# A change to a kernel

A Trainium2 kernel in raw Bass for eight cores. Each change is traced through the code before it is run; then its result is given, and at the end why.

## The inputs

From the reference program:

~~~python
D_MODEL = 1024
BATCH = 8
SEQ = 2048
DEPTH = 1
DEC_BATCH = 16
DEC_SEQ = 16
PAST_LEN = 2048
CHUNK = 64
RET_HEADS = 4
RET_DK = 128
RET_DV = 128
RET_THETA = 10000.0
RET_W = RET_HEADS * RET_DV
SWA_HEADS = 8
SWA_KV_HEADS = 2
SWA_HD = 64
SWA_REP = SWA_HEADS // SWA_KV_HEADS
SWA_WINDOW = 128
SWA_NB = SWA_WINDOW // CHUNK
SWA_ROT_DIM = SWA_HD // 4
SWA_THETA = 500000.0
SWA_W = SWA_HEADS * SWA_HD
MIX_W = RET_W + SWA_W
D_FF = 4 * D_MODEL
PROJ_SPLITS = (RET_HEADS * RET_DK, RET_HEADS * RET_DK, RET_W, RET_W, SWA_W, SWA_KV_HEADS * SWA_HD, SWA_KV_HEADS * SWA_HD)
PROJ_OFFSETS = tuple(int(o) for o in np.cumsum(PROJ_SPLITS)[:-1])
PROJ_W = int(sum(PROJ_SPLITS))
ALPHA = (2.0 * DEPTH) ** 0.25
BETA = (8.0 * DEPTH) ** -0.25
LN_EPS = 1e-5
GN_EPS = 1e-5
NEG_INF = -1e30
def setup_inputs(seed: int = 0) -> dict:
    key = jax.random.key(seed)
    ks = jax.random.split(key, 16)
    win = min(SWA_WINDOW, PAST_LEN)
    f32 = jnp.float32
    return {
        "x_prompt": jax.random.normal(ks[0], (BATCH, SEQ, D_MODEL), f32),
        "x_sample": jax.random.normal(ks[1], (DEC_BATCH, DEC_SEQ, D_MODEL), f32),
        "cache_swa_k": jax.random.normal(ks[2], (DEPTH, DEC_BATCH, win, SWA_KV_HEADS, SWA_HD), f32),
        "cache_swa_v": jax.random.normal(ks[3], (DEPTH, DEC_BATCH, win, SWA_KV_HEADS, SWA_HD), f32),
        "state_ret": 0.5 * jax.random.normal(ks[4], (DEPTH, DEC_BATCH, RET_HEADS, RET_DK, RET_DV), f32),
        "w_in": jax.random.normal(ks[5], (DEPTH, D_MODEL, PROJ_W), f32) * D_MODEL ** -0.5,
        "ret_gn_w": 1.0 + 0.02 * jax.random.normal(ks[6], (DEPTH, RET_W), f32),
        "swa_sinks": 0.5 * jax.random.normal(ks[7], (DEPTH, SWA_HEADS), f32),
        "w_out": jax.random.normal(ks[8], (DEPTH, MIX_W, D_MODEL), f32) * (MIX_W ** -0.5) * BETA,
        "ln1_w": 1.0 + 0.02 * jax.random.normal(ks[9], (DEPTH, D_MODEL), f32),
        "ln1_b": 0.02 * jax.random.normal(ks[10], (DEPTH, D_MODEL), f32),
        "w_up": jax.random.normal(ks[11], (DEPTH, D_MODEL, D_FF), f32) * D_MODEL ** -0.5,
        "w_down": jax.random.normal(ks[12], (DEPTH, D_FF, D_MODEL), f32) * (D_FF ** -0.5) * BETA,
        "ln2_w": 1.0 + 0.02 * jax.random.normal(ks[13], (DEPTH, D_MODEL), f32),
        "ln2_b": 0.02 * jax.random.normal(ks[14], (DEPTH, D_MODEL), f32),
    }
~~~

## The kernel

This version passes the check below. Parts that the changes do not touch are left out, as marked.

~~~python
import contextlib
import numpy as np
import concourse.bass as bass
import concourse.mybir as mybir
from concourse.bass_utils import run_bass_kernel_spmd
F32 = mybir.dt.float32
BF16 = mybir.dt.bfloat16
AF = mybir.ActivationFunctionType
ALU = mybir.AluOpType
AX = mybir.AxisListType
D = 1024
SEQ = 2048
NTP = 16
NT = 17
# ... lines 15 to 73 left out
NS = NT
def tile_of(s):
    return NTP if s == 0 else s - 1
def rows_of(t):
    return 64 if t == NTP else 128
def chunk_index(s, cc):
    return 0 if s == 0 else 2 * s - 1 + cc
def chunks_of(s):
    return (0,) if s == 0 else (0, 1)
def key_chunks(s, cc):
# ... lines 84 to 91 stand in the diff
DN0 = [0]
# ... lines 93 to 101 stand in the diff
def y_index(t, u=None):
    return [x for v in range(15, 20) for x in parts(v)].index(t)
def build_nc():
    nc = bass.Bass("TRN2", target_bir_lowering=False)
    def din(name, shape):
        return nc.dram_tensor(name, list(shape), F32, kind="ExternalInput").ap()
    def dout(name, shape):
        return nc.dram_tensor(name, list(shape), F32, kind="ExternalOutput").ap()
    xp = din("xp", [SEQ, D])
# ... lines 111 to 129 left out
    y_p = dout("y_p", [SEQ, D])
    y_s = dout("y_s", [2, 16, D])
# ... lines 132 to 138 left out
    with es:
        def sem(name):
            return es.enter_context(nc.semaphore(name))
# ... lines 142 to 148 left out
        WB = sb("WB", [128, 8192], BF16)
        Wo = WB[:, :].rearrange("p (k e) -> p k e", k=8)
        yacc = sb("yacc", [128, NT, D], F32)
        lnw_b = sb("lnw_b", [128, D], F32)
        lnb_b = sb("lnb_b", [128, D], F32)
# ... lines 154 to 158 left out
        lmv4 = sb("lmv4", [128, 4, 2], F32)
# ... lines 160 to 164 left out
        PB = [es.enter_context(nc.psum_tensor("pb%d" % i, [128, 512], F32)) for i in range(8)]
# ... lines 166 to 175 left out
        xb = [sb1("xb%d" % i, [128, D], BF16) for i in range(2)]
# ... lines 177 to 195 left out
        S = sb1("S", [128, 4, 128], F32)
# ... lines 197 to 201 left out
        on = sb1("on", [128, 512], F32)
# ... lines 203 to 230 left out
        x1T += [sb("x1T%d" % b, [128, 8, BCOL[b]], BF16) for b in range(2, 5)]
# ... lines 232 to 234 left out
        lrs4 = sb("lrs4", [128, 4], F32)
        mrs4 = sb("mrs4", [128, 4], F32)
        nmr4 = sb("nmr4", [128, 4], F32)
        d_ctab, d_cms, d_id, d_gn, d_ln1, d_ln2, d_sink, d_xc = (sem(n) for n in ("d_ctab", "d_cms", "d_id", "d_gn", "d_ln1", "d_ln2", "d_sink", "d_xc"))
        d_win = {n: sem("d_win_" + n) for n in GROUPS}
# ... lines 240 to 247 stand in the diff
        d_wdn = [[sem("d_wdn%d_%d" % (i, k)) for k in range(4)] for i in range(2)]
        d_x1T = pair("d_x1T")
        (g_xs0, g_init, g_sink, g_q, g_k, g_S, g_lve, g_lrs0, g_lrs, g_lnw, g_x1, g_ts, g_gve, g_grs, g_mix, g_qtm0, g_qtm, g_kS,
         g_os, g_hT, g_e1, g_e2, g_e3, g_rs2, g_w2) = (sem(n) for n in (
             "g_xs0", "g_init", "g_sink", "g_q", "g_k", "g_S", "g_lve", "g_lrs0", "g_lrs", "g_lnw", "g_x1", "g_ts", "g_gve", "g_grs",
# ... lines 253 to 260 stand in the diff
             "v_rq", "v_rk", "v_sr", "v_sq", "v_sk", "v_skf", "v_mx", "v_nm", "v_den", "v_rden", "v_pvn", "v_tr", "v_mask", "v_S", "v_gst",
             "v_gmv", "v_gate", "v_gn", "v_oadd", "v_lst", "v_lmv", "v_lst2", "v_st2", "v_w2", "v_yadd", "v_y"))
        s_ph2 = sem("s_ph2")
        BANK = {"sq": 0, "skv": 1, "q": 2, "k": 0, "v": 1, "g": 2}
# ... lines 265 to 270 stand in the diff
        def n_qkT(s):
            return 16 * (s // 2) if s % 2 == 0 else 16 * (s // 2 + 1)
        def n_PT(s, cc):
            return 16 * (s + 1 if cc == 0 else s)
        def wup(bi, i):
            if bi == 0:
                p = WA[:, i * 2048:(i + 1) * 2048]
            elif i < 3:
                p = WA[:, 16384 + i * 2048:16384 + (i + 1) * 2048]
            else:
                p = wsp[:, :]
            return p.rearrange("p (k e) -> p k e", k=8)
        def wdn(bi, fc):
# ... lines 284 to 289 stand in the diff
            return 4 + n % 4
        def rows_y(t):
            return slice(64, 96) if t == NTP else slice(0, 128)
        def tensor_program(pe):
            def proj(s, name):
# ... lines 295 to 298 left out
                for kc in range(8):
                    ins = pe.matmul(PB[BANK[name]][0:R, 0:c1 - c0], lhsT=xT[s % 2][:, kc, 0:R], rhs=w_in_sb(name)[:, kc, :],
                                    start=(kc == 0), stop=(kc == 7))
# ... lines 302 to 315 stand in the diff
            def proj_q(s):
                if s >= 1:
                    pe.wait_ge(v_gate, s)
# ... lines 319 to 328 left out
            def ret_scores(s):
                R, p = rows_of(tile_of(s)), s % 2
                if s == 0:
                    pe.wait_ge(v_tr, TR["qk"])
                else:
# ... lines 334 to 339 stand in the diff
                ins.then_inc(p_sc, 1)
            def ret_outputs(s):
                R, p = rows_of(tile_of(s)), s % 2
                pe.wait_ge(v_mask, s + 1)
                pe.wait_ge(a_v, s + 1)
                if s == NS - 1:
                    pe.wait_ge(v_gn, s)
                elif s >= 1:
                    pe.wait_ge(v_pvn, s)
                if s == 0:
                    pe.wait_ge(a_Sb, 2)
                    pe.wait_ge(g_qtm, 2)
                elif s >= 2:
                    pe.wait_ge(a_Sb, s + 1)
# ... lines 354 to 363 left out
                for b, (r0, r1) in enumerate(spans):
                    if b == 1:
                        pe.wait_ge(v_S, 1)
# ... lines 367 to 370 left out
            def swa_scores(s, cc):
                p, ci = s % 2, chunk_index(s, cc)
                pe.wait_ge(d_sq[p], 48 * (s // 2 + 1))
                if ci >= 1:
                    pe.wait_ge(a_ex, ci)
# ... lines 376 to 398 left out
            def swa_values(s):
                if s == 0:
                    pe.wait_ge(d_cv, 64)
                for cc in chunks_of(s):
                    if s == NS - 1:
                        pe.wait_ge(v_tr, TR["P%d" % cc])
                    else:
                        pe.wait_ge(d_PT[cc], n_PT(s, cc))
                pe.wait_ge(a_V, s + 1)
# ... lines 408 to 419 left out
                for cc in range(2):
                    nk = key_chunks(s, cc)
                    c = 2 * (s - 1) + cc
                    for hf in range(2):
                        sl = (hf * 2 + cc) * 65
                        for k in range(nk):
                            for g in range(2):
                                gs = slice(64 * g, 64 * g + 64)
                                ins = pe.matmul(PB[B_PV[g]][:, sl:sl + 65], lhsT=PT[cc][gs, k * 2 + hf, :],
                                                rhs=Vr[gs, (c - nk + 1 + k) % 8, 0:65], start=(k == 0), stop=(k == nk - 1))
                ins.then_inc(p_pv, 1)
            def out_proj(s):
                R, p = rows_of(tile_of(s)), s % 2
                if s < NS - 1:
                    pe.wait_ge(d_mr[p], 16 * (s // 2 + 1))
                else:
                    pe.wait_ge(v_tr, TR["mix"])
                if s == 0:
                    pe.wait_ge(a_wo, 8)
                    pe.wait_ge(g_os, 1)
                elif s >= NS - 2:
                    pe.wait_ge(v_tr, TR["o%d" % s])
# ... lines 442 to 452 stand in the diff
                            lhsT = mixT[p][:, kc, 0:R]
                        elif s == 0:
                            lhsT = swaT[0][:, (kc - 4) * 64:(kc - 3) * 64]
# ... lines 456 to 462 stand in the diff
                for j in range(nb):
                    ins = pe.transpose(PBb[bank][:, j * R:(j + 1) * R], src[0:R, j * 128:(j + 1) * 128], ident[0:R, 0:R])
                ins.then_inc(p_tr, 1)
            def qk_first():
                pe.wait_ge(d_id, 16)
                pe.wait_ge(g_k, 1)
                transposes(B_SC, qk_tm[0], 64, 8)
            def P_last(cc):
                pe.wait_ge(a_ex, chunk_index(NS - 1, 1) + 1)
# ... lines 472 to 487 left out
            def mlp_up(u, fcs=range(8)):
                grp, b = u // 5, u % 5
                bi, use, ncol = grp % 2, 16 * (grp // 2 + 1), BCOL[b]
                if u == 0 and fcs[0] == 0:
                    pe.wait_ge(v_gate, NS)
                    pe.wait_ge(v_S, n_kv(NS - 1))
                if grp == 0 and fcs[0] == 0:
                    last = X1_ORDER.index(BLK[b][-1])
                    for n in (last - 1, last):
                        pe.wait_ge(d_x1T[n % 2], n_x(n))
                for fc in fcs:
                    n = 8 * u + fc
                    if n >= 2:
                        pe.wait_ge(a_hr, n - 1)
# ... lines 502 to 564 left out
        def scalar_program(act):
            def sq_copy(s):
# ... lines 567 to 570 left out
                act.copy(sqk_tm[0:R, 0:512].rearrange("p (r g d) -> p g r d", r=4, g=2),
                         PB[BANK["sq"]][0:R, :].rearrange("p (g r d) -> p g r d", g=2, r=4)).then_inc(a_sq, 1)
            def skv_copies(s):
# ... lines 574 to 586 left out
                ins.then_inc(a_V, 1)
                if s in (0, NS - 1):
                    if s:
                        act.wait_ge(d_x1T[0], n_x(6))
                    act.copy(skf[0:R, :], bank[0:R, 0:128]).then_inc(a_kvf, 1)
                    act.copy(svf[0:R, :], bank[0:R, 128:256]).then_inc(a_kvf, 1)
            def exps(s, cc):
                ci = chunk_index(s, cc)
                act.wait_ge(v_nm, ci + 1)
                if n_PT(s, cc) > 16:
                    act.wait_ge(d_PT[cc], n_PT(s, cc) - 16)
                if s == 0:
                    act.wait_ge(g_init, 1)
                    Pv = P[0][:, 0:384].rearrange("p (k g j) -> p k g j", k=3, g=2)
                    for g in range(2):
                        bank = PB[B_SWA[g]]
# ... lines 603 to 605 left out
                    ins.then_inc(a_ex, 1)
# ... lines 607 to 609 left out
                for g in range(2):
                    for hf in range(2):
                        o = cc * 4 + g * 2 + hf
                        ins = act.activation(Pv[:, 0:nk, hf, g, :],
# ... lines 614 to 619 stand in the diff
                act.activation(sexp[s % 2][:, 0:w], ts[:, 0:w], AF.Exp).then_inc(a_sexp, 1)
            def v_decay(s):
                R = rows_of(tile_of(s))
# ... lines 623 to 626 left out
                for h in range(4):
                    ins = act.activation(v2[s % 2][0:R, h * 128:(h + 1) * 128], PB[BANK["v"]][0:R, h * 128:(h + 1) * 128],
                                         AF.Copy, scale=dv[:, h:h + 1])
                ins.then_inc(a_v, 1)
            def gate_tanh(s):
# ... lines 632 to 635 left out
                act.activation(gw[s % 2][0:R, :], PB[BANK["g"]][0:R, :], AF.Tanh, scale=0.5).then_inc(a_th, 1)
            def state_cast(s):
                if s == 0:
                    for b in range(2):
                        act.wait_ge(d_st[b], 16)
                        act.copy(Sb_s[b][:, :, :], S_s[b][:, :, :]).then_inc(a_Sb, 1)
                elif s >= 2:
                    act.wait_ge(v_S, n_kv(s - 1))
                    act.wait_ge(p_o, s)
                    act.copy(Sb[:, :, :], S[:, :, :]).then_inc(a_Sb, 1)
            def ln_normalise(s):
# ... lines 647 to 649 left out
                act.activation(yacc[0:R, t, :], yacc[0:R, t, :], AF.Identity, bias=nmr[0:R, :], scale=lrs[0:R, :]).then_inc(a_lnn, 1)
            def scale_w_out(kcs):
                if kcs[0] == 0:
                    act.wait_ge(d_gn, 16)
                    act.mul(gcol, gcol, 0.5 / ALPHA).then_inc(a_gcol, 1)
                    act.wait_ge(a_gcol, 1)
                    act.wait_ge(d_wo, 48)
                for kc in kcs:
                    if kc < 4:
                        act.activation(Wo[:, kc, :], yacc[:, 8 + kc, :], AF.Copy, scale=gcol[:, kc:kc + 1]).then_inc(a_wo, 1)
                    else:
                        act.mul(Wo[:, kc, :], yacc[:, 8 + kc, :], 1.0 / ALPHA).then_inc(a_wo, 1)
            def x1_cast(t):
                n, R = X1_ORDER.index(t), rows_of(t)
                act.wait_ge(g_x1, n + 1)
                if n >= 2:
                    act.wait_ge(d_x1T[n % 2], n_x(n - 2))
# ... lines 667 to 670 left out
                act.copy(x1bf[n % 2][0:R, :], yacc[0:R, t, :]).then_inc(a_x1bf, 1)
            def relu(u, fc):
# ... lines 673 to 676 left out
                act.activation(hr[n % 2][:, 0:ncol], PB[up_bank(fc)][:, 0:ncol], AF.Relu).then_inc(a_hr, 1)
            def y_normalise(u, ti):
                t = parts(u)[ti]
                rs = rows_y(t)
                act.wait_ge(g_rs2, (u - 15) + 1 if u < NU - 1 else 5 + ti)
                act.activation(yacc[rs, t, :], yacc[rs, t, :], AF.Identity, bias=nmr4[rs, ti:ti + 1],
                               scale=lrs4[rs, ti:ti + 1]).then_inc(a_n2, 1)
# ... lines 684 to 688 left out
            for s in range(NS):
# ... lines 690 to 702 left out
                    v_decay(s + 1)
                if s == 1:
                    scale_w_out(range(4, 8))
# ... lines 706 to 711 stand in the diff
                relu(0, fc)
            x1_cast(BLK[2][0])
            for u in range(1, NU):
                for fc in range(8):
                    relu(u, fc)
                    if 2 <= u <= 3 and fc < len(BLK[u + 1]):
                        x1_cast(BLK[u + 1][fc])
                    if u == 1 and fc == 7:
                        x1_cast(BLK[2][1])
# ... lines 721 to 731 stand in the diff
            def rope_sq(s):
                R, rtb = rows_of(tile_of(s)), rtab[s % 2]
                ps = PB[BANK["sq"]][0:R, :].rearrange("p (h d) -> p h d", d=64)[:, :, 0:16]
                dve.wait_ge(d_rtab[s % 2], 16 * (s // 2 + 1))
                dve.wait_ge(a_sq, s + 1)
                TT(srA[0:R, 0:8, :].rearrange("p h (two i) -> p h two i", two=2), ps.rearrange("p h (two i) -> p h two i", two=2),
                   rtb[0:R, 192:200].unsqueeze(1).unsqueeze(1).broadcast_to([R, 8, 2, 8]), op=ALU.mult)
                TT(srB[0:R, 0:8, :], ps, rtb[0:R, 200:216].unsqueeze(1).broadcast_to([R, 8, 16]), op=ALU.mult).then_inc(v_sr, 1)
# ... lines 740 to 745 left out
                TT(out[:, :, :, 8:16], A[:, :, :, 8:16], B[:, :, :, 0:8], op=ALU.add).then_inc(v_sq, 1)
            def rope_sk(s):
                R, rtb = rows_of(tile_of(s)), rtab[s % 2]
                ps = PB[BANK["skv"]][0:R, 0:128].rearrange("p (h d) -> p h d", d=64)[:, :, 0:16]
                dve.wait_ge(a_V, s + 1)
                if s in (0, NS - 1):
                    dve.wait_ge(a_kvf, 2 if s == 0 else 4)
                TT(srA[0:R, 8:10, :].rearrange("p h (two i) -> p h two i", two=2), ps.rearrange("p h (two i) -> p h two i", two=2),
                   rtb[0:R, 192:200].unsqueeze(1).unsqueeze(1).broadcast_to([R, 2, 2, 8]), op=ALU.mult)
                TT(srB[0:R, 8:10, :], ps, rtb[0:R, 200:216].unsqueeze(1).broadcast_to([R, 2, 16]), op=ALU.mult).then_inc(v_sr, 1)
# ... lines 756 to 760 left out
                TT(out[:, :, 8:16], A[:, :, 8:16], B[:, :, 0:8], op=ALU.add).then_inc(v_sk, 1)
                if s in (0, NS - 1):
                    outf = heads(skf[0:R, :])
                    TT(outf[:, :, 0:8], A[:, :, 0:8], B[:, :, 8:16], op=ALU.add)
                    TT(outf[:, :, 8:16], A[:, :, 8:16], B[:, :, 0:8], op=ALU.add).then_inc(v_skf, 1)
            def rope_products(s, name, done):
# ... lines 767 to 770 left out
                TT(h4(rB[0:R, :]), h4(bank), rtb[0:R, 64:192].unsqueeze(1).broadcast_to([R, 4, 128]), op=ALU.mult).then_inc(done, 1)
# ... lines 772 to 844 left out
            def ret_mask(s):
# ... lines 846 to 852 left out
                TT(scT[0:R, :, 0:R], h4(PB[B_SC][0:R, :])[:, :, 0:R], cm, op=ALU.mult).then_inc(v_mask, 1)
            def state_update(s):
                if s == 0:
                    for b in range(2):
                        dve.wait_ge(g_S, b + 1)
                        dve.wait_ge(p_kv, b + 1)
                        TT(S_s[b][:, :, :], S_s[b][:, :, :], h4(PB[B_SC][:, :]), op=ALU.add).then_inc(v_S, 1)
                    return
                dve.wait_ge(p_kv, n_kv(s))
                if s == 1:
                    dve.wait_ge(d_rets[0], 16)
                    dve.tensor_copy(S[:, :, :], h4(PB[B_SC][:, :])).then_inc(v_S, 1)
                else:
                    dve.wait_ge(g_S, s + 1)
                    TT(S[:, :, :], S[:, :, :], h4(PB[B_SC][:, :]), op=ALU.add).then_inc(v_S, 1)
# ... lines 868 to 877 left out
            def gate(s):
                R, p = rows_of(tile_of(s)), s % 2
                dve.wait_ge(a_th, s + 1)
                dve.scalar_tensor_tensor(gw[p][0:R, :], gw[p][0:R, :], 1.0, PB[BANK["g"]][0:R, :], op0=ALU.add,
                                         op1=ALU.mult).then_inc(v_gate, 1)
            def gn_gate(s):
# ... lines 884 to 888 left out
                for h in range(4):
                    hs = slice(h * 128, (h + 1) * 128)
                    ins = dve.scalar_tensor_tensor(on[0:R, hs], PB[B_O][0:R, hs], gmv[0:R, h, 0:1], gw[p][0:R, hs],
                                                   op0=ALU.subtract, op1=ALU.mult)
                ins.then_inc(v_gn, 1)
# ... lines 894 to 904 stand in the diff
                ln_stats(s, yacc[:, t, :], R)
            def ln_stats(n, src, R):
                for hf in range(2):
                    ins = dve.bn_stats(lst[0:R, hf, :], src[0:R, hf * 512:(hf + 1) * 512])
# ... lines 909 to 911 left out
            def y_add(u, ti):
                t = parts(u)[ti]
                rs, b = rows_y(t), u % 5
                if u < 5:
                    dve.wait_ge(a_x1bf, X1_ORDER.index(t) + 1)
                    if t == NTP:
                        dve.wait_ge(d_xc, 32)
                for hf in range(2):
                    n = DN0[u] + 2 * ti + hf
                    dve.wait_ge(p_dn, n + 1)
                    if u >= 5:
                        dve.wait_ge(v_yadd, DN0[u - 5] + 2 * ti + hf + 1)
                    ysl = yacc[rs, t, hf * 512:(hf + 1) * 512]
                    if u < 5:
                        dve.scalar_tensor_tensor(ysl, ysl, ALPHA, PB[dn_bank(n)][rs, :], op0=ALU.mult, op1=ALU.add).then_inc(v_yadd, 1)
                    else:
                        TT(ysl, ysl, PB[dn_bank(n)][rs, :], op=ALU.add).then_inc(v_yadd, 1)
            def y_stats(u, ti):
                t = parts(u)[ti]
                rs, k = rows_y(t), y_index(t)
                dve.wait_ge(v_yadd, DN0[u] + 2 * ti + 2)
                if ti == 0 and u >= 16:
                    dve.wait_ge(g_rs2, u - 15)
                for hf in range(2):
                    ins = dve.bn_stats(lst4[rs, ti, hf, :], yacc[rs, t, hf * 512:(hf + 1) * 512])
                ins.then_inc(v_lst2, 1)
# ... lines 938 to 943 stand in the diff
                dve.wait_ge(a_n2, y_index(t) + 1)
                dve.wait_ge(d_ln2, 32)
# ... lines 946 to 951 stand in the diff
                TT(yacc[rs, t, :], yacc[rs, t, :], lnb_b[rs, :], op=ALU.add).then_inc(v_y, 1)
            rope_sq(0)
            rope_sk(0)
# ... lines 955 to 987 left out
            values_normalise(NS - 1)
            residual(NS - 2)
# ... lines 990 to 1017 stand in the diff
                i = s % 2
                if s >= 2:
                    pool.wait_ge(d_xT[i], 16 * (s // 2))
                pool.dma_start(out=xb[i][:, :], in_=xp[(s - 1) * 128:s * 128, :]).then_inc(d_xb[i], 16)
# ... lines 1022 to 1025 left out
            def rope_add(s, name, off):
# ... lines 1027 to 1029 left out
                TT(out[:, :, 0:64], A[:, :, 0:64], B[:, :, 64:128], op=ALU.add)
                return TT(out[:, :, 64:128], A[:, :, 64:128], B[:, :, 0:64], op=ALU.add)
            def rope_q(s):
                pool.wait_ge(v_rq, s + 1)
                if s >= 2:
                    if s >= 3:
                        pool.wait_ge(d_qkT[s % 2], n_qkT(s - 2))
                    pool.wait_ge(p_kv, s)
                rope_add(s, "q", 0).then_inc(g_q, 1)
            def rope_k(s):
                pool.wait_ge(v_rk, s + 1)
                rope_add(s, "k", 512).then_inc(g_k, 1)
            def state_scale(s):
                if s == 0:
                    for b in range(2):
                        pool.wait_ge(a_Sb, b + 1)
                        TT(S_s[b][:, :, :], S_s[b][:, :, :], C("gc_s").unsqueeze(2).broadcast_to([128, 4, 128]),
                           op=ALU.mult).then_inc(g_S, 1)
                elif s >= 2:
                    pool.wait_ge(a_Sb, s + 1)
                    TT(S[:, :, :], S[:, :, :], C("gc").unsqueeze(2).broadcast_to([128, 4, 128]), op=ALU.mult).then_inc(g_S, 1)
            def ln_rstd(s):
                R = rows_of(tile_of(s))
                pool.wait_ge(v_lmv, s + 1)
                if s >= 1:
                    pool.wait_ge(a_lnn, s)
                TT(lve[0:R, :], lmv[0:R, 1:2], C("epsl", R), op=ALU.add).then_inc(g_lve, 1)
# ... lines 1057 to 1129 left out
            pool.memset(yacc[0:64, NTP, :], 0.0).then_inc(g_xs0, 1)
            pool.wait_ge(g_xs0, 1)
            for b in range(2):
                pool.dma_start(out=xb[0][b * 32:b * 32 + 16, :], in_=xs[b]).then_inc(d_xb[0], 16)
# ... lines 1134 to 1158 left out
            pool.dma_start(out=yacc[:, 8:12, :], in_=w_out[0:512, :].rearrange("(k p) m -> p k m", p=128)).then_inc(d_wo, 16)
            for g in range(2):
                pool.dma_start(out=yacc[64 * g:64 * g + 64, 12:16, :],
                               in_=w_out[512 + g * 256:768 + g * 256, :].rearrange("(r d) m -> d r m", d=64)).then_inc(d_wo, 16)
            pool.wait_ge(d_sink, 32)
            pool.tensor_scalar(nsink[:, :], snk, -1.0, None, op0=ALU.mult).then_inc(g_sink, 1)
            pool.tensor_scalar(nsink_s[:, :], snk_s, -1.0, None, op0=ALU.mult).then_inc(g_sink, 1)
            pool.wait_ge(g_sink, 2)
            pool.wait_ge(d_ctab, 16)
            rope_q(0)
            rope_k(0)
# ... lines 1170 to 1177 stand in the diff
                if s >= 2:
                    ln_rstd(s - 2)
                if s == 1:
# ... lines 1181 to 1200 left out
            def square(u, fc):
                n, ncol = 8 * u + fc, BCOL[u % 5]
                pool.wait_ge(a_hr, n + 1)
                if fc == 0 and u >= 2:
                    pool.wait_ge(p_dn, DN0[u - 1])
                TT(hT[u % 2][:, fc, 0:ncol], hr[n % 2][:, 0:ncol], hr[n % 2][:, 0:ncol], op=ALU.mult).then_inc(g_hT, 1)
            n_e = [0]
            def y_rstd(c0, c1, n_st, n_norm):
                pool.wait_ge(v_st2, n_st)
                if n_norm:
                    pool.wait_ge(a_n2, n_norm)
                n_e[0] += 1
                pool.tensor_scalar(lve4[:, c0:c1], lmv4[:, c0:c1, 1], LN_EPS, None, op0=ALU.add).then_inc(g_e1, 1)
                pool.wait_ge(g_e1, n_e[0])
                TT(lrs4[:, c0:c1], lve4[:, c0:c1], nh4[:, c0:c1], op=ALU.pow).then_inc(g_e2, 1)
                pool.wait_ge(g_e2, n_e[0])
                TT(mrs4[:, c0:c1], lmv4[:, c0:c1, 0], lrs4[:, c0:c1], op=ALU.mult).then_inc(g_e3, 1)
                pool.wait_ge(g_e3, n_e[0])
                TT(nmr4[:, c0:c1], mrs4[:, c0:c1], neg4[:, c0:c1], op=ALU.mult).then_inc(g_rs2, 1)
            def y_weight(u, ti):
                t = parts(u)[ti]
                pool.wait_ge(a_n2, y_index(t) + 1)
                TT(yacc[:, t, :], yacc[:, t, :], lnw_b[:, :], op=ALU.mult).then_inc(g_w2, 1)
            def y_before(u):
                return sum(len(parts(v)) for v in range(15, u))
# ... lines 1226 to 1232 left out
            for u in range(2, NU):
                for fc in range(8):
# ... lines 1235 to 1238 left out
                    if u in LOAD_AT and fc % every == 0 and LOAD_AT[u][1] + fc // every < 8:
                        grp, i = LOAD_AT[u][0], LOAD_AT[u][1] + fc // every
                        if i == 0 and grp >= 2:
                            pool.wait_ge(p_dn, DN0[u - 1])
                        if i < 4:
# ... lines 1244 to 1259 stand in the diff
                    sp.wait_ge(g_xs0, 1)
                    for b in range(2):
                        sp.dma_start(out=yacc[b * 32:b * 32 + 16, NTP, :], in_=xs[b]).then_inc(d_x[0], 16)
                else:
                    t = s - 1
                    if t in (6, 7):
                        sp.wait_ge(p_pv, 1)
# ... lines 1267 to 1280 stand in the diff
            def sq_transposes(s):
                i, t = s % 2, tile_of(s)
                sp.wait_ge(v_sk, s + 1)
                if s >= 2:
                    sp.wait_ge(p_ss, 2 * s - 3)
                for cc in range(2):
                    if s == 0:
                        sp.dma_start_transpose(out=sqT[0][:, cc * 64:cc * 64 + 64].rearrange("p (r q) -> p r q", r=4),
                                               in_=sqk_tm[cc * 32:cc * 32 + 16, 0:512]).then_inc(d_sq[i], 16)
                    else:
                        sp.dma_start_transpose(out=sqT[i][:, cc * 256:cc * 256 + 256].rearrange("p (r q) -> p r q", r=4),
                                               in_=sqk_tm[cc * 64:cc * 64 + 64, 0:512]).then_inc(d_sq[i], 16)
                R, sk0 = rows_of(t), (3 if s == 0 else t % 4) * 128
                sp.dma_start_transpose(out=skT[:, sk0:sk0 + R].unsqueeze(1), in_=sqk_tm[0:R, 512:640]).then_inc(d_sq[i], 16)
            def qk_transpose(s):
# ... lines 1296 to 1299 left out
                sp.dma_start_transpose(out=qkT[i][:, :, 0:R], in_=qk_tm[i][0:R, :]).then_inc(d_qkT[i], 16)
            def P_transpose(s, cc):
                sp.wait_ge(a_ex, chunk_index(s, cc) + 1)
                if s >= 1:
                    sp.wait_ge(p_pv, s)
                nb = 3 if s == 0 else 6
                sp.dma_start_transpose(out=PT[cc][:, 0:nb, :], in_=P[cc][:, 0:nb * 128]).then_inc(d_PT[cc], 16)
            def o_transposes(s):
                i = s % 2
                sp.wait_ge(v_pvn, s + 1)
                if s == 0:
                    sp.dma_start_transpose(out=osT.unsqueeze(1), in_=o_sb[:, 0:128]).then_inc(d_os, 16)
                    return
                if s == 1:
                    sp.wait_ge(g_os, 1)
                if s >= 2:
                    sp.wait_ge(p_op, 2 * (s - 1))
                for rr in range(2):
                    sp.dma_start_transpose(out=swaT[i][:, rr * 256:rr * 256 + 256].rearrange("p (f q) -> p f q", f=4),
                                           in_=o_sb[rr * 64:rr * 64 + 64, :]).then_inc(d_ms[i], 16)
            def mix_transpose(s):
# ... lines 1321 to 1324 left out
                sp.dma_start_transpose(out=mixT[i][:, :, 0:R], in_=mix_tm[0:R, :]).then_inc(d_mr[i], 16)
            def x1_transpose(t):
                n = X1_ORDER.index(t)
                sp.wait_ge(a_x1bf, n + 1)
                if t == NTP:
                    for b in range(2):
                        sp.dma_start_transpose(out=x1T[0][:, :, 384 + 16 * b:400 + 16 * b],
                                               in_=x1bf[n % 2][32 * b:32 * b + 16, :]).then_inc(d_x1T[n % 2], 16)
                        sp.dma_start(out=yacc[64 + 16 * b:80 + 16 * b, NTP, :],
                                     in_=yacc[32 * b:32 * b + 16, NTP, :]).then_inc(d_xc, 16)
# ... lines 1335 to 1348 left out
            for b in range(2):
                sp.dma_start(out=S_s[b][:, :, :], in_=st_in[b].rearrange("h d e -> d h e")).then_inc(d_st[b], 16)
            sq_transposes(0)
# ... lines 1352 to 1357 stand in the diff
            for b in range(2):
                sp.dma_start(out=k_s[b], in_=skf[b * 32:b * 32 + 16, :]).then_inc(d_kvs, 16)
# ... lines 1360 to 1377 stand in the diff
                        sp.dma_start(out=ret_s[b].rearrange("h d e -> d h e"), in_=S_s[b][:, :, :]).then_inc(d_rets[b], 16)
                mix_transpose(s)
                if s == 0:
                    sp.dma_start(out=lnw_b[:, :], in_=ln1w.broadcast_to([128, D])).then_inc(d_ln1, 16)
                    sp.dma_start(out=lnb_b[:, :], in_=ln1b.broadcast_to([128, D])).then_inc(d_ln1, 16)
# ... lines 1383 to 1385 left out
            sp.wait_ge(a_kvf, 4)
            sp.dma_start(out=k_p, in_=skf[:, :]).then_inc(d_kvp, 16)
            sp.dma_start(out=v_p, in_=svf[:, :]).then_inc(d_kvp, 16)
            sp.wait_ge(v_S, n_kv(NS - 1))
# ... lines 1390 to 1394 left out
            for t in range(6, NTP):
                x1_transpose(t)
            sp.wait_ge(g_x1, NS)
# ... lines 1398 to 1413 stand in the diff
            block.scalar(scalar_program)
            block.vector(vector_program)
            block.gpsimd(gpsimd_program)
# ... lines 1417 to 1419 left out
def kernel(x_prompt, x_sample, cache_swa_k, cache_swa_v, state_ret, w_in, ret_gn_w, swa_sinks,
# ... lines 1421 to 1449 left out
    y_p = np.stack([rs[c]["y_p"] for c in range(8)], axis=0)
    y_s = np.concatenate([rs[c]["y_s"] for c in range(8)], axis=0)
# ... lines 1452 to 1458 left out
~~~

## The check

Each version is built for the chip and then run in the instruction-level simulator with its race detector on. The run must end, and the outputs must be finite and agree with the reference within bounds. A version can fail by a data race, a semaphore race, a deadlock, NaN or inf, wrong values, a read of memory that it has not written, or a refusal by the build. The simulator fills memory that was never written with NaN and refuses most reads of bytes that still belong to an earlier tile.

## Change 1, to the kernel above

~~~diff
--- before.py
+++ after.py
@@ -84,8 +84,8 @@
     return min(3, 2 * (s - 1) + cc + 1)
 def n_kv(s):
     return s + 2
-BLK = [[0, 1, 2], [3, 4, 5], [6, 7, 8], [9, 10, 11], [12, 13, 14, 15]]
-BCOL = [416, 384, 384, 384, 512]
+BLK = [[0, 1, 2], [3, 4, 5], [6, 7, 8], [9, 10, 11, 12], [13, 14, 15]]
+BCOL = [416, 384, 384, 512, 384]
 NU = 20
 def parts(u):
     return BLK[u % 5] + ([NTP] if u % 5 == 0 else [])
@@ -93,9 +93,9 @@
 for _u in range(NU):
     DN0.append(DN0[-1] + 2 * len(parts(_u)))
 UNIT_SEQ = [("down", 0)]
-for _u in range(2, NU):
+for _u in range(2, NU - 1):
     UNIT_SEQ += [("up", _u), ("down", _u - 1)]
-UNIT_SEQ.append(("down", NU - 1))
+UNIT_SEQ += [("down", NU - 2), ("up", NU - 1), ("down", NU - 1)]
 LOAD_AT = {3: (1, 0), 4: (1, 4), 6: (2, 0), 7: (2, 3), 8: (2, 6), 11: (3, 0), 12: (3, 3), 13: (3, 6)}
 X1_ORDER = [NTP] + list(range(NTP))
 BLOCK_OF = {t: b for b, tl in enumerate(BLK) for t in tl}
@@ -240,8 +240,9 @@
         d_wo = sem("d_wo")
         def pair(name):
             return [sem(name + "%d" % i) for i in range(2)]
-        d_rtab, d_xb, d_xT, d_x, d_qkT, d_sq, d_PT, d_mr, d_ms, d_st, d_rets = (pair(n) for n in (
-            "d_rtab", "d_xb", "d_xT", "d_x", "d_qkT", "d_sq", "d_PT", "d_mr", "d_ms", "d_st", "d_rets"))
+        d_x = [sem("d_x%d" % i) for i in range(3)]
+        d_rtab, d_xb, d_xT, d_qkT, d_sq, d_PT, d_mr, d_ms, d_st, d_rets = (pair(n) for n in (
+            "d_rtab", "d_xb", "d_xT", "d_qkT", "d_sq", "d_PT", "d_mr", "d_ms", "d_st", "d_rets"))
         d_os, d_ck, d_ckT, d_cv, d_kvs, d_kvp, d_retp, d_y = (sem(n) for n in (
             "d_os", "d_ck", "d_ckT", "d_cv", "d_kvs", "d_kvp", "d_retp", "d_y"))
         d_wup = [[sem("d_wup%d_%d" % (i, k)) for k in range(4)] for i in range(2)]
@@ -253,8 +254,8 @@
              "g_mix", "g_qtm0", "g_qtm", "g_kS", "g_os", "g_hT", "g_e1", "g_e2", "g_e3", "g_rs2", "g_w2"))
         p_proj, p_sc, p_o, p_kv, p_ss, p_pv, p_op, p_up, p_dn, p_tr = (sem(n) for n in (
             "p_proj", "p_sc", "p_o", "p_kv", "p_ss", "p_pv", "p_op", "p_up", "p_dn", "p_tr"))
-        (a_gcol, a_wo, a_sq, a_V, a_kvf, a_v, a_th, a_Sb, a_ex, a_sexp, a_lnn, a_x1bf, a_hr, a_n2) = (sem(n) for n in (
-            "a_gcol", "a_wo", "a_sq", "a_V", "a_kvf", "a_v", "a_th", "a_Sb", "a_ex", "a_sexp", "a_lnn", "a_x1bf",
+        (a_gcol, a_wo, a_sq, a_V, a_kvf, a_v, a_th, a_Sb, a_ex, a_sexp, a_lnn, a_xb, a_x1bf, a_hr, a_n2) = (sem(n) for n in (
+            "a_gcol", "a_wo", "a_sq", "a_V", "a_kvf", "a_v", "a_th", "a_Sb", "a_ex", "a_sexp", "a_lnn", "a_xb", "a_x1bf",
             "a_hr", "a_n2"))
         (v_rq, v_rk, v_sr, v_sq, v_sk, v_skf, v_mx, v_nm, v_den, v_rden, v_pvn, v_tr, v_mask, v_S, v_gst, v_gmv, v_gate, v_gn, v_oadd,
          v_lst, v_lmv, v_lst2, v_st2, v_w2, v_yadd, v_y) = (sem(n) for n in (
@@ -265,6 +266,8 @@
         B_SC, B_O, B_SWA, B_PV = 3, 4, (5, 6), (7, 4)
         def n_x(s):
             return 16 * ((s + 1) // 2) if s % 2 else 32 + 16 * (s // 2)
+        def n_xf(s):
+            return 16 * (s // 3 + 1) + (16 if s % 3 == 0 else 0)
         def n_ms(s):
             return 32 * ((s + 1) // 2) if s % 2 else 32 * (s // 2)
         TR = {"qk": 1, "P0": 2, "P1": 3, "o15": 4, "mix": 5, "o16": 6}
@@ -284,6 +287,8 @@
             if bi == 0:
                 return WA[:, 8192 + fc * 1024:8192 + (fc + 1) * 1024]
             return WB[:, fc * 1024:(fc + 1) * 1024]
+        def op_bank(s, hf):
+            return (1, B_SC)[hf] if s < NS - 2 else hf
         def up_bank(fc):
             return 2 + fc % 2
         def dn_bank(n):
@@ -302,14 +307,12 @@
                 ins.then_inc(p_proj, 1)
             def proj_sq(s):
                 pe.wait_ge(d_xT[s % 2], 16 * (s // 2 + 1))
-                if s >= 3:
-                    pe.wait_ge(v_oadd, 2 * (s - 3) + 1)
                 if s >= 1:
                     pe.wait_ge(v_rk, s)
                 proj(s, "sq")
             def proj_skv(s):
                 if s >= 3:
-                    pe.wait_ge(v_oadd, 2 * (s - 3) + 2)
+                    pe.wait_ge(v_oadd, 2 * (s - 3) + 1)
                 if s >= 1:
                     pe.wait_ge(a_v, s)
                 proj(s, "skv")
@@ -334,6 +337,8 @@
                     pe.wait_ge(d_qkT[p], n_qkT(s))
                 if s >= 1:
                     pe.wait_ge(v_S, n_kv(s - 1))
+                if s >= 2:
+                    pe.wait_ge(v_oadd, 2 * (s - 2) + 2)
                 for h in range(4):
                     ins = pe.matmul(PB[B_SC][0:R, h * 128:h * 128 + R], lhsT=qkT[p][:, 4 + h, 0:R], rhs=qkT[p][:, h, 0:R],
                                     start=True, stop=True)
@@ -442,11 +447,16 @@
                 else:
                     pe.wait_ge(d_ms[p], n_ms(s))
                 for hf in range(2):
-                    if hf == 0 and s + 2 < NS:
-                        pe.wait_ge(v_rk, s + 3)
-                    elif hf == 1 and s + 2 < NS:
+                    if s < NS - 2 and hf == 0:
                         pe.wait_ge(a_v, s + 3)
-                    elif s >= 1:
+                    elif s < NS - 2:
+                        pe.wait_ge(v_S, n_kv(s + 1))
+                    elif s == NS - 2 and hf == 0:
+                        pe.wait_ge(v_rk, NS)
+                    elif s == NS - 2:
+                        pe.wait_ge(a_v, NS)
+                        pe.wait_ge(v_oadd, 2 * (s - 1) + 1)
+                    else:
                         pe.wait_ge(v_oadd, 2 * (s - 1) + hf + 1)
                     for kc in range(8):
                         if kc < 4:
@@ -456,7 +466,7 @@
                         else:
                             o = ((kc - 4) % 2) * 256 + ((kc - 4) // 2) * 128
                             lhsT = swaT[p][:, o:o + 128]
-                        ins = pe.matmul(PB[hf][0:R, :], lhsT=lhsT, rhs=Wo[:, kc, hf * 512:(hf + 1) * 512],
+                        ins = pe.matmul(PB[op_bank(s, hf)][0:R, :], lhsT=lhsT, rhs=Wo[:, kc, hf * 512:(hf + 1) * 512],
                                         start=(kc == 0), stop=(kc == 7))
                     ins.then_inc(p_op, 1)
             def transposes(bank, src, R, nb):
@@ -614,6 +624,10 @@
                                              PB[B_SWA[g]][:, hf * 256:hf * 256 + nk * 64].rearrange("p (k j) -> p k j", k=nk),
                                              AF.Exp, bias=nm[s % 2][:, o:o + 1], scale=0.125)
                 ins.then_inc(a_ex, 1)
+            def x_cast(s):
+                act.wait_ge(d_x[s % 3], n_xf(s))
+                act.wait_ge(d_xT[s % 2], 16 * (s // 2))
+                act.copy(xb[s % 2][:, :], yacc[:, s - 1, :]).then_inc(a_xb, 1)
             def sink_exp(s):
                 w = 2 if s == 0 else 8
                 act.wait_ge(g_ts, s + 1)
@@ -706,6 +720,8 @@
                 sink_exp(s)
                 if nxt:
                     gate_tanh(s + 1)
+                if s + 3 < NS:
+                    x_cast(s + 3)
                 if 3 <= s < 10:
                     x1_cast(X1_ORDER[s - 3])
             for fc in range(8):
@@ -721,11 +737,15 @@
                         ln_normalise(NS - 2)
                         ln_normalise(NS - 1)
                         x1_cast(BLK[2][2])
-                    if u >= 17 and fc % 2 == 1 and fc // 2 < len(parts(u - 2)):
+                    if u in (17, 18) and fc % 2 == 1 and fc // 2 < len(parts(u - 2)):
                         y_normalise(u - 2, fc // 2)
-            for u in (NU - 2, NU - 1):
-                for ti in range(len(parts(u))):
-                    y_normalise(u, ti)
+                    if u == NU - 1 and fc % 2 == 1:
+                        y_normalise(NU - 2, fc // 2)
+                if u == NU - 2:
+                    for ti in range(len(parts(NU - 3))):
+                        y_normalise(NU - 3, ti)
+            for ti in range(2):
+                y_normalise(NU - 1, ti)
         def vector_program(dve):
             TT = dve.tensor_tensor
             n_sr = [0]
@@ -894,11 +914,11 @@
             def residual(s):
                 t = tile_of(s)
                 R = rows_of(t)
-                dve.wait_ge(d_x[s % 2], n_x(s))
+                dve.wait_ge(d_x[s % 3], n_xf(s))
                 for hf in range(2):
                     dve.wait_ge(p_op, 2 * s + hf + 1)
                     ysl = yacc[0:R, t, hf * 512:(hf + 1) * 512]
-                    TT(ysl, ysl, PB[hf][0:R, :], op=ALU.add).then_inc(v_oadd, 1)
+                    TT(ysl, ysl, PB[op_bank(s, hf)][0:R, :], op=ALU.add).then_inc(v_oadd, 1)
                 dve.wait_ge(v_oadd, 2 * s + 2)
                 if s >= 1:
                     dve.wait_ge(g_lrs, s)
@@ -938,6 +958,7 @@
                 dve.wait_ge(v_lst2, k + 1)
                 dve.bn_aggr(lmv4[rs, ti, :], lst4[rs, ti, :, :]).then_inc(v_st2, 1)
             n_w2 = [0]
+            n_rstd = 7
             def y_weight(u, ti):
                 t = parts(u)[ti]
                 rs = rows_y(t)
@@ -946,6 +967,19 @@
                 TT(yacc[rs, t, :], yacc[rs, t, :], lnw_b[rs, :], op=ALU.mult).then_inc(v_w2, 1)
                 n_w2[0] += 1
                 dve.wait_ge(v_w2, n_w2[0])
+            def y_centre_weight(u, ti):
+                t = parts(u)[ti]
+                dve.wait_ge(v_st2, y_index(t) + 1)
+                dve.wait_ge(d_ln2, 32)
+                dve.scalar_tensor_tensor(yacc[:, t, :], yacc[:, t, :], lmv4[:, ti, 0:1], lnw_b[:, :], op0=ALU.subtract,
+                                         op1=ALU.mult).then_inc(v_w2, 1)
+                n_w2[0] += 1
+                dve.wait_ge(v_w2, n_w2[0])
+            def y_scale_bias(u, ti):
+                t = parts(u)[ti]
+                dve.wait_ge(g_e2, n_rstd)
+                dve.scalar_tensor_tensor(yacc[:, t, :], yacc[:, t, :], lrs4[:, ti:ti + 1], lnb_b[:, :], op0=ALU.mult,
+                                         op1=ALU.add).then_inc(v_y, 1)
             def y_bias(u, ti):
                 t = parts(u)[ti]
                 rs = rows_y(t)
@@ -990,28 +1024,34 @@
             o_copy(NS - 1)
             residual(NS - 1)
             for kind, u in UNIT_SEQ:
-                if kind == "up":
-                    if u >= 17:
-                        for ti in range(len(parts(u - 2))):
-                            y_weight(u - 2, ti)
-                            y_bias(u - 2, ti)
-                elif u < NU - 1:
+                if kind == "up" and u in (17, 18):
+                    for ti in range(len(parts(u - 2))):
+                        y_weight(u - 2, ti)
+                        y_bias(u - 2, ti)
+                if kind == "up" and u == NU - 1:
+                    for ti in range(len(parts(NU - 2))):
+                        y_weight(NU - 2, ti)
+                        y_bias(NU - 2, ti)
+                if kind == "down" and u < NU - 1:
                     for ti in range(len(parts(u))):
                         y_add(u, ti)
                         if u >= 15:
                             y_stats(u, ti)
-            for ti in range(4):
-                y_add(NU - 1, ti)
-                y_stats(NU - 1, ti)
-                if ti < 3:
-                    dve.wait_ge(g_w2, ti + 1)
-                    y_bias(NU - 2, ti)
-            for ti in range(4):
-                if ti < 2:
-                    dve.wait_ge(g_w2, 4 + ti)
-                else:
-                    y_weight(NU - 1, ti)
-                y_bias(NU - 1, ti)
+                        if u == NU - 2 and ti < 3:
+                            dve.wait_ge(g_w2, ti + 1)
+                            y_bias(NU - 3, ti)
+            u = NU - 1
+            for ti in range(2):
+                y_add(u, ti)
+                y_stats(u, ti)
+            dve.wait_ge(g_w2, 4)
+            y_bias(u, 0)
+            y_add(u, 2)
+            y_stats(u, 2)
+            y_centre_weight(u, 2)
+            y_scale_bias(u, 2)
+            dve.wait_ge(g_w2, 5)
+            y_bias(u, 1)
         def gpsimd_program(pool):
             TT = pool.tensor_tensor
             def load_xb(s):
@@ -1170,8 +1210,6 @@
             sample_keys()
             for s in range(NS):
                 nxt = s + 1 < NS
-                if 1 <= s < NS - 2:
-                    load_xb(s + 2)
                 state_scale(s)
                 if s == 0:
                     sample_queries()
@@ -1244,16 +1282,20 @@
                             load_up(grp, i)
                         else:
                             load_down(grp, i - 4)
-                    if u >= 17 and fc == 0:
+                    if u in (17, 18) and fc == 0:
                         y_rstd(0, len(parts(u - 2)), y_before(u - 1), y_before(u - 2))
-            y_rstd(0, 3, y_before(NU - 1), y_before(NU - 2))
-            pool.wait_ge(d_ln2, 32)
-            for ti in range(3):
-                y_weight(NU - 2, ti)
-            for ti in range(4):
-                y_rstd(ti, ti + 1, y_before(NU - 1) + ti + 1, y_before(NU - 1))
-                if ti < 2:
-                    y_weight(NU - 1, ti)
+                    if u == NU - 2 and fc == 7:
+                        pool.wait_ge(d_ln2, 32)
+                        y_rstd(0, len(parts(u - 1)), y_before(u), y_before(u - 1))
+                        for ti in range(len(parts(u - 1))):
+                            y_weight(u - 1, ti)
+                        y_rstd(0, len(parts(u)), y_before(u + 1), y_before(u))
+            u = NU - 1
+            y_rstd(0, 1, y_before(u) + 1, y_before(u))
+            y_weight(u, 0)
+            y_rstd(1, 2, y_before(u) + 2, y_before(u))
+            y_rstd(2, 3, y_before(u) + 3, y_before(u))
+            y_weight(u, 1)
         def sync_program(sp):
             def load_x(s):
                 if s == 0:
@@ -1267,14 +1309,17 @@
                         sp.wait_ge(d_rets[1], 16)
                     if t >= 7:
                         sp.wait_ge(a_wo, 8)
-                    sp.dma_start(out=yacc[:, t, :], in_=xp[t * 128:(t + 1) * 128, :]).then_inc(d_x[s % 2], 16)
+                    sp.dma_start(out=yacc[:, t, :], in_=xp[t * 128:(t + 1) * 128, :]).then_inc(d_x[s % 3], 16)
             def load_rtab(s):
                 if s >= 2:
                     sp.wait_ge(v_rk, s - 1)
                 sp.dma_start(out=rtab[s % 2][:, :], in_=rtab_d[tile_of(s)]).then_inc(d_rtab[s % 2], 16)
             def x_transpose(s):
                 R, i = rows_of(tile_of(s)), s % 2
-                sp.wait_ge(d_xb[i], n_x(s))
+                if s < 3:
+                    sp.wait_ge(d_xb[i], n_x(s))
+                else:
+                    sp.wait_ge(a_xb, s - 2)
                 if s >= 2:
                     sp.wait_ge(p_proj, NGRP * (s - 1))
                 sp.dma_start_transpose(out=xT[i][:, :, 0:R], in_=xb[i][0:R, :]).then_inc(d_xT[i], 16)
@@ -1352,6 +1397,7 @@
             x_transpose(1)
             load_x(0)
             load_x(1)
+            load_x(2)
             sp.dma_start(out=gcol, in_=gnw).then_inc(d_gn, 16)
             sp.wait_ge(v_skf, 1)
             sp.wait_ge(a_kvf, 2)
@@ -1360,18 +1406,19 @@
                 sp.dma_start(out=v_s[b], in_=svf[b * 32:b * 32 + 16, :]).then_inc(d_kvs, 16)
             x_transpose(2)
             for s in range(NS - 1):
+                if s + 3 < NS:
+                    load_x(s + 3)
                 if s + 2 < NS:
                     load_rtab(s + 2)
-                    load_x(s + 2)
+                if s >= 1:
+                    o_transposes(s - 1)
                 if 1 <= s < NS - 2:
                     x_transpose(s + 2)
-                if s >= 1:
-                    o_transposes(s - 1)
                 sq_transposes(s + 1)
                 P_transpose(s, 0)
+                if s >= 1:
+                    P_transpose(s, 1)
                 qk_transpose(s + 1)
-                if s >= 1:
-                    P_transpose(s, 1)
                 if s == 0:
                     for b in range(2):
                         sp.wait_ge(v_S, b + 1)
@@ -1398,16 +1445,16 @@
             sp.dma_start(out=lnw_b[:, :], in_=ln2w.broadcast_to([128, D])).then_inc(d_ln2, 16)
             sp.dma_start(out=lnb_b[:, :], in_=ln2b.broadcast_to([128, D])).then_inc(d_ln2, 16)
             n = 0
-            for u in range(15, NU):
-                for t in parts(u):
-                    sp.wait_ge(v_y, y_index(t) + 1)
-                    if t < NTP:
-                        sp.dma_start(out=y_p[t * 128:(t + 1) * 128, :], in_=yacc[:, t, :]).then_inc(d_y, 16)
+            done = [t for u in range(15, NU - 1) for t in parts(u)] + [13, 15, 14]
+            for k, t in enumerate(done):
+                sp.wait_ge(v_y, k + 1)
+                if t < NTP:
+                    sp.dma_start(out=y_p[t * 128:(t + 1) * 128, :], in_=yacc[:, t, :]).then_inc(d_y, 16)
+                    n += 16
+                else:
+                    for b in range(2):
+                        sp.dma_start(out=y_s[b], in_=yacc[64 + 16 * b:80 + 16 * b, NTP, :]).then_inc(d_y, 16)
                         n += 16
-                    else:
-                        for b in range(2):
-                            sp.dma_start(out=y_s[b], in_=yacc[64 + 16 * b:80 + 16 * b, NTP, :]).then_inc(d_y, 16)
-                            n += 16
             sp.wait_ge(d_y, n)
         with nc.Block() as block:
             block.tensor(tensor_program)
~~~

### Trace

1. Diff, in order.
 - `BLK`/`BCOL`: the four-tile block becomes b=3 (512 columns), b=4 has 384.
 - `UNIT_SEQ`: down 18 moves before up 19.
 - `d_x`: three semaphores; `n_xf` added; `a_xb` added.
 - `op_bank`: out_proj(s) for s<15 uses banks 1 and 3, else 0 and 1.
 - PE waits: `proj_sq` loses v_oadd, `proj_skv` changes threshold, `ret_scores` gains v_oadd, `out_proj` waits rewritten.
 - ACT: `x_cast` fills `xb` from `yacc`; y_normalise schedule changes.
 - DVE: residual's semaphore and bank, `y_centre_weight`, `y_scale_bias`, new tail.
 - Pool: `load_xb(s+2)` leaves the loop; y_rstd/y_weight tail changes.
 - SP: load_x runs three ahead, x_transpose waits on a_xb, transposes are reordered, y stores go in order 13, 15, 14.

2. Blocks. Do columns fit? x1T[2..4] is allocated by BCOL: 384+512+384 equals the old 384+384+512. Unit 4 already used 512 columns of hr, hT and a bank. ACT casts at u=2 for fc 0..3 tiles 9..12, at u=3 tiles 13..15, still in X1_ORDER. `mlp_up` takes `BLK[b][-1]`, so b=3 waits for n=12 and 13. DN0 at group boundaries keeps its value, as each group has 17 tiles. Closed.

3. Bank 1 under out_proj(s), s<15, hf 0. The previous contents are v of s+2; `pe.wait_ge(a_v, s + 3)` covers the ScalarE read. The next writer is skv(s+3): `v_oadd, 2 * (s - 3) + 1` gives 2s+1, the hf 0 add. First trip: skv(3) waits 1. Last: skv(16) waits 27, residual(13) hf 0. Bank 0 no longer hosts these outputs, so the removed proj_sq wait guarded nothing left behind.

4. Bank 3, hf 1. `v_S, n_kv(s + 1)`: for s=0 this is 3, meaning two sample updates plus state_update(1). The next writer is ret_scores(s+2), which waits v_oadd 2s+2; ret_scores(2) waits 2, ret_scores(16) waits 30. Could this be a cycle? ret_scores(s+2) needs out_proj(s), which needs kv(s+1). That is consistent if PE issues kv(s+1), out_proj(s), ret_scores(s+2), and DVE puts residual(s) between state_update(s+1) and ret_mask(s+2). The loop bodies of both engines are left out; the DVE tail calls residual(15) just after values_normalise(16), which fits residual(s-1) in iteration s. Nothing printed contradicts it.

5. Bank edges at the end. s=15 hf 0, bank 0: `v_rk, NS` frees k of 16. hf 1, bank 1: a_v 17 and v_oadd 29, the bank 1 read of residual(14). s=16: 31 and 32. The hf 1 add of residual(14) in bank 3 is ordered before ret_scores(16), hence before up 0 in banks 2 and 3. Bank-by-bank semaphores are what the Trainium skill's PSUM page asks for, and every reuse has one.

6. n_xf. load_x(0) posts 32 on d_x[0]; load 3 makes 48, and n_xf(3)=16·2+16=48. n_xf(1)=16, n_xf(4)=32, n_xf(15)=16·6+16=112, which is 32+5·16. n_xf(16)=96 on d_x[1], loads 1,4,7,10,13,16: six. Exact.

7. Can another load meet a wait? For s≥3, load_x(s+3) is issued in SP iteration s, after x_transpose(s) waited on a_xb, which follows x_cast(s)'s wait on d_x. The early ones differ: load_x(3) is issued without an SP wait on load_x(0), while residual(0) waits 32. The DMA page warns that two DMAs in flight on one semaphore can fill each other's count. The earlier code had the shape `load_x(2)` behind load_x(0) on d_x[0] with the same threshold, all on the SP queue. Here too, load 3 follows later work: SP first waits `v_skf, 1` and `a_kvf, 2`, which do not include d_x[0]. So on silicon the count may be ambiguous; the simulator's check accepted this exact pattern (same queue, same 32, one following 16) for every s of the earlier version, and the new one has it only for s=0,1,2. It adds no new kind of overlap.

8. x_cast data. `yacc[:, s-1, :]` is written by load_x(s) and awaited in full. WAR on xb: `d_xT[s % 2] >= 16*(s//2)`; s=3 gives 16 (transpose 1), s=4 gives 32 (0 and 2), s=16 gives 128, eight transposes. x_transpose(s) waits a_xb s-2: transpose 3 waits 1, transpose 16 waits 14, and the casts number 14. The residual write of the tile follows through a_xb, d_xT, p_proj and p_op. Tiles 8..15 hold w_out staging: load for t≥7 waits a_wo 8; t=6,7 keep p_pv and d_rets.

9. Deadlock by timing? x_cast(s+3) in ACT iteration s needs load_x(s+3), first in SP iteration s, and x_transpose(s+1), SP iteration s-1. x_transpose(s+2) in SP iteration s needs the cast of ACT iteration s-1. Forward only.

10. SP reorder. o_transposes(s-1) waits v_pvn s and an older p_op, 2(s-2). PT(s-1) was issued one SP iteration before. P_transpose(s,1) now precedes qk_transpose(s+1); it needs exps(s,1), and only ret_scores(s+1) needs the latter. A cycle would need PE to issue ret_scores(s+1) before swa_scores(s,1); the PE loop is left out, so this rests unseen.

11. Tail counts. y_rstd calls: u=17, u=18 fc 0, two at u=18 fc 7, three for unit 19: seven, matching `n_rstd = 7`. y_normalise thresholds 1,2,3,4,5,6 match. g_w2: 3 for unit 17, then 4 and 5. y_before(19)=4+3+3+4=14; tiles 13,14,15 have indices 14,15,16.

12. Tail order. At u=18 fc 7 Pool waits v_st2 for unit 17 (PE down 17 needs only older hT), weights unit 17 after ACT normalises it, then waits for unit 18's stats. DVE's down 18 interleaves y_bias(17) behind g_w2; PE's down 18 needs squares issued earlier. ACT normalises unit 18 inside relu of unit 19. lmv4 reuse: y_stats(18,0) waits g_rs2 3, y_stats(19,0) waits 4. No cycle.

13. Last three tiles. DVE: adds and stats of 0 and 1, bias 0 after g_w2 4, then tile 15: centre_weight after v_st2 17, scale_bias after g_e2 7, then bias 1 after g_w2 5. Pool's order rstd 0, weight 0, rstd 1, rstd 2, weight 1 supplies these; rstd 2 needs only v_st2 17, given before scale_bias blocks. ((y-mean)·w)·rstd+b equals the norm. v_y is then 15,16,17 for tiles 13,15,14, as `done` lists. lrs4 column 2 is rewritten only after a_n2 14.

14. Weighing: the riskiest access is out_proj's bank 3 write, closed by `v_S, n_kv(s + 1)` and the new v_oadd wait in ret_scores. What remains is unseen loop order (steps 4 and 10) and the shared d_x count (step 7). The forecast is a pass.

Verdict before the run: it passes the check (chance of passing: 77 in 100).

### Result

The version passed the check. It also gave the right result on a Trainium2 chip.

## Why change 1 passed

A near version failed with a data race:

~~~text
RaceCondition: Single-core race (core 0)
READ(yacc) without proper synchronization with prior op WRITE(yacc) which is Pool instruction #504, but this READ is only synchronized with Pool instructions through #501. The current op is SDMA packets on HWDGE queue of SP (qSPDynamicHW) engines 0,1,2,3,4,5,6,7,8,9,10,11,12,13,14,15 (#253 on engine 0).
Prior Instruction I-9496 :  PL TensorTensor out=[dt.float32@yacc_set+14336:[[17408, 128], [1, 1024]]] in=[dt.float32@yacc_set+14336:[[17408, 128], [1, 1024]], dt.float32@lnw_b_set:[[1024, 128], [1, 1024]]] op=AluOpType.mult  update:S[g_w2]++1
[cut]
~~~

From that version to this one:

~~~diff
--- before.py
+++ after.py
@@ -1446,14 +1446,14 @@
             sp.dma_start(out=lnb_b[:, :], in_=ln2b.broadcast_to([128, D])).then_inc(d_ln2, 16)
             n = 0
-            for u in range(15, NU):
-                for t in parts(u):
-                    sp.wait_ge(v_y, y_index(t) + 1)
-                    if t < NTP:
-                        sp.dma_start(out=y_p[t * 128:(t + 1) * 128, :], in_=yacc[:, t, :]).then_inc(d_y, 16)
+            done = [t for u in range(15, NU - 1) for t in parts(u)] + [13, 15, 14]
+            for k, t in enumerate(done):
+                sp.wait_ge(v_y, k + 1)
+                if t < NTP:
+                    sp.dma_start(out=y_p[t * 128:(t + 1) * 128, :], in_=yacc[:, t, :]).then_inc(d_y, 16)
+                    n += 16
+                else:
+                    for b in range(2):
+                        sp.dma_start(out=y_s[b], in_=yacc[64 + 16 * b:80 + 16 * b, NTP, :]).then_inc(d_y, 16)
                         n += 16
-                    else:
-                        for b in range(2):
-                            sp.dma_start(out=y_s[b], in_=yacc[64 + 16 * b:80 + 16 * b, NTP, :]).then_inc(d_y, 16)
-                            n += 16
             sp.wait_ge(d_y, n)
         with nc.Block() as block:
~~~

The easiest place to break is the store of the last three tiles. The vector tail now finishes them in the order 13, 15, 14: `y_bias(u, 0)`, then `y_scale_bias(u, 2)`, then `y_bias(u, 1)` behind `dve.wait_ge(g_w2, 5)`. All three raise the same `v_y`, so its values 15, 16 and 17 mean tiles 13, 15 and 14. The line `done = [...] + [13, 15, 14]` with `sp.wait_ge(v_y, k + 1)` gives tile 14 the threshold 17, after Pool's weighting and the bias.

The near version kept `sp.wait_ge(v_y, y_index(t) + 1)`, which is 16 for tile 14. Tile 15 supplies that count, so tile 14 could leave while Pool was still multiplying it. The message fits: the prior write is a Pool mult on `yacc_set+14336`, and 14336 = 14·1024 is tile 14, with update `g_w2`. The reader is an SP DMA, likely tile 14's store; its address is cut.

Its ordering through Pool #501 likely comes from `dve.wait_ge(g_e2, n_rstd)`: the pow is followed by two multiplies and then the weighting, #504.

The deciding rule comes from the code: a shared counter names a tile only by the order of its increments.

The trace in hindsight. The forecast was right. Step 13 decided it: it matched `v_y` 15, 16, 17 to tiles 13, 15, 14 and to `done`. Step 14 ranked a bank 3 write as riskiest instead.

Step 7, "same 32" "for every s": only s=0 and s=3 wait 32 in the earlier version (`n_x(1)` is 16, `n_x(2)` is 48, `n_x(3)` is 32), and loads follow only for s=0 to 14.
Step 10, "only ret_scores(s+1) needs the latter": `rope_q(s+3)` also waits `d_qkT` at `n_qkT(s+1)`.
Step 13, "rstd 2 needs only v_st2 17": it also waits `a_n2` 14, and on Pool follows a weighting that waits `a_n2` 15.

Steps 4 and 10 rested on left-out loops; the pass settles those orders in the simulator. Step 7's shared-count doubt is closed by the code: before `residual(s)`, DVE's `gate(s+2)` waits `a_th` s+3, which ACT raises only after `x_cast(s+3)` has waited for both loads.

To carry over. When a change reorders the work that raises one shared counter, recompute for each waiter which tile's increment reaches its threshold, and check that the consumer follows the new order.
